# A change to a kernel

A Trainium2 kernel in Tile for eight cores. Each change is traced through the code before it is run; then its result is given, and at the end why.

## The inputs

From the reference program:

~~~python
D_MODEL = 2048
BATCH = 1
SEQ = 1024
DEPTH = 1
D_MIX = D_MODEL
D_HGRN = D_MIX // 2
D_GLA = D_MIX - D_HGRN
HGRN_DK = 128
HGRN_HEADS = D_HGRN // HGRN_DK
HGRN_DV = D_HGRN // HGRN_HEADS
GLA_HEADS = 4
GLA_DK_TOTAL = D_GLA // 2
GLA_DK = GLA_DK_TOTAL // GLA_HEADS
GLA_DV = D_GLA // GLA_HEADS
GLA_GATE_RANK = 16
GLA_GATE_TAU = 16.0
PLE_DIM = 256
CHUNK = 64
EPS = 1e-6
IN_SPLITS = [D_HGRN, D_HGRN, D_HGRN, D_HGRN,
             GLA_DK_TOTAL, GLA_DK_TOTAL, D_GLA, D_GLA,
             GLA_GATE_RANK]
D_IN = sum(IN_SPLITS)
kernel_name = "hgrn2_gla_parallel_heads_ple"
_drawn_inputs = setup_float32
def setup_float32(seed: int = 0) -> dict:
    key = jax.random.key(0)
    ks = jax.random.split(key, 16)
    f32 = jnp.float32
    nrm = lambda k, shape, s: (jax.random.normal(k, shape, f32) * s)
    gain = lambda k, shape: 1.0 + 0.02 * jax.random.normal(k, shape, f32)
    return {
        "x": jax.random.normal(ks[0], (BATCH, SEQ, D_MODEL), f32),
        "p": jax.random.normal(ks[1], (DEPTH, BATCH, SEQ, PLE_DIM), f32),
        "norm_mix_w": gain(ks[2], (DEPTH, D_MODEL)),
        "w_in": nrm(ks[3], (DEPTH, D_MODEL, D_IN), D_MODEL ** -0.5),
        "hgrn_lb": nrm(ks[4], (DEPTH + 1, D_HGRN), 0.1),
        "gla_gate_w2": nrm(ks[5], (DEPTH, GLA_GATE_RANK, GLA_DK_TOTAL), GLA_GATE_RANK ** -0.5),
        "gla_gate_b": nrm(ks[6], (DEPTH, GLA_DK_TOTAL), 0.01),
        "hgrn_norm_w": gain(ks[7], (DEPTH, D_HGRN)),
        "gla_norm_w": gain(ks[8], (DEPTH, D_GLA)),
        "w_out": nrm(ks[9], (DEPTH, D_MIX, D_MODEL), D_MIX ** -0.5),
        "ple_proj": nrm(ks[10], (DEPTH, PLE_DIM, D_MODEL), PLE_DIM ** -0.5),
        "ple_norm_w": gain(ks[11], (DEPTH, D_MODEL)),
        "ple_gate_norm_w": gain(ks[12], (DEPTH, D_MODEL)),
        "ple_gate_w": nrm(ks[13], (DEPTH, D_MODEL, D_MODEL), D_MODEL ** -0.5),
        "ple_gate_b": nrm(ks[14], (DEPTH, D_MODEL), 0.01),
        "final_norm_w": gain(ks[15], (D_MODEL,)),
    }
def setup_float32(seed=0):
    import zlib
    import numpy as np
    out = dict(_drawn_inputs(seed))
    spreads = {}
    factors = {'norm_mix_w': 3.28,
     'hgrn_lb': 8.0,
     'gla_gate_b': 30.002,
     'hgrn_norm_w': 86.989,
     'gla_norm_w': 91.462,
     'ple_norm_w': 200.0,
     'ple_gate_norm_w': 64.0,
     'ple_gate_b': 200.0,
     'final_norm_w': 20.712}
    for name, (base, spread) in spreads.items():
        noise = np.random.default_rng([zlib.crc32(name.encode()), seed]).standard_normal(out[name].shape)
        drawn = base * np.exp(spread * noise) if base else spread * noise
        out[name] = __import__('jax').numpy.asarray(drawn.astype(out[name].dtype))
    for name, factor in factors.items():
        out[name] = (out[name] * factor).astype(out[name].dtype)
    return out
def setup_inputs():
    return {k: jnp.asarray(v).astype(jnp.bfloat16) for k, v in setup_float32(0).items()}
~~~

## The kernel

This version passes the check below.

~~~python
from contextlib import ExitStack
import numpy as np
from concourse import bass, mybir
from concourse.libnrt import PhysicalAddress, get_dma_mask_from_physical, logical_to_physical_core_id
from concourse.kernels.custom_comms.operand import DstId, remote_transfer
BF = mybir.dt.bfloat16
F32 = mybir.dt.float32
U16 = mybir.dt.uint16
ACT = mybir.ActivationFunctionType
OP = mybir.AluOpType
AX = mybir.AxisListType
POOL = mybir.EngineType.Pool
SP = mybir.EngineType.SP
DVE = mybir.EngineType.DVE
PEE = mybir.EngineType.PE
ACTE = mybir.EngineType.Activation
RG = [list(range(8))]
D = 2048
KT = 16
EPS = 1e-6
SCALE = 128.0 ** -0.5
LEVELS = (2, 4, 8, 16, 32, 64)
T = 512
def input_shard_spec():
    return {"x": (None, "core_a", None), "p": (None, None, "core_a", None)}
def core_of(arm, r):
    pd = logical_to_physical_core_id(arm.logical - arm.logical % 8 + r, arm.node_id_4, trn_type="TRN2")
    return PhysicalAddress.from_phys(pd), get_dma_mask_from_physical(int(arm) % 128, pd)
def level_masks():
    j = np.arange(128)[:, None]
    i = np.arange(128)[None, :]
    ms = [((j // 2 == i // 2) & (j <= i))]
    for m in (2, 4, 8):
        ms.append(((j // (2 * m) == i // (2 * m)) & (j % (2 * m) < m))[:, (i[0] % (2 * m)) >= m])
    return np.concatenate([m.astype(np.float32) for m in ms], 1)
def halves(t, m):
    v = t.rearrange("p (n two m) -> p n two m", two=2, m=m)
    return v[:, :, 0, :], v[:, :, 1, :]
def kernel(tc, ins, outs):
    nc = tc.nc
    V, S, G, PE = nc.vector, nc.scalar, nc.gpsimd, nc.tensor
    x, out, w_in = ins["x"][0], outs[0][0], ins["w_in"][0]
    with (
        tc.sbuf_pool(name="big", bufs=1) as big,
        tc.sbuf_pool(name="one", bufs=1) as one,
        tc.sbuf_pool(name="two", bufs=2) as two,
        tc.psum_pool(name="pacc", bufs=3) as pacc,
        tc.psum_pool(name="ptp", bufs=2) as ptp,
        tc.psum_pool(name="psc", bufs=3) as psc,
        ExitStack() as order,
    ):
        def acc(shape=(128, 512), dt=F32):
            return pacc.tile(list(shape), dt, name="acc", tag="acc")
        def tps(shape, dt=BF):
            return ptp.tile(list(shape), dt, name="tp", tag="tp")
        def scb(shape=(128, 4, 128), dt=F32):
            return psc.tile(list(shape), dt, name="sc", tag="sc")
        WH, WG, GAT = 0, 32768, 32768 + 25152
        wf, wq, wi, wz = [big.tile([128, KT, 256], BF, name=f"wh{i}", offset=WH + 8192 * i) for i in range(4)]
        gv = big.tile([128, KT, 272], BF, name="gv", offset=WG)
        gkw = big.tile([128, KT, 128], BF, name="gkw", offset=WG + 8704)
        gqw = big.tile([128, KT, 128], BF, name="gqw", offset=WG + 12800)
        gz = big.tile([128, KT, 256], BF, name="gz", offset=WG + 16896)
        xt = [big.tile([128, D], BF, name=f"xt{i}", offset=GAT + 4096 * i) for i in range(4)]
        xs = [big.tile([128, D], BF, name=f"xs{i}", offset=GAT + 16384 + 4096 * i) for i in range(2)]
        idf = big.tile([128, 128], F32, name="idf", offset=GAT + 24576)
        mkf = big.tile([128, 320], F32, name="mkf", offset=GAT + 25088)
        po = big.tile([128, 4, 256], BF, name="po", offset=GAT + 26368)
        rsB = big.tile([128, T], F32, name="rsB", offset=GAT + 28416)
        UT = GAT + 33024
        uT = big.tile([128, KT, T], BF, name="uT", offset=UT)
        def wload(dst, col, n):
            nc.sync.dma_start(out=dst, in_=w_in[:, bass.ds(col, n)].rearrange("(k p) c -> p k c", p=128))
        def xload(i):
            nc.sync.dma_start(out=xt[i][:], in_=x[i * 128:(i + 1) * 128, :])
        ident_d = nc.inline_tensor(np.eye(128, dtype=np.float32), name="ident_f32")
        masks_d = nc.inline_tensor(level_masks(), name="masks_f32")
        nc.scalar.dma_start(out=idf[:], in_=ident_d[:, :])
        xload(0)
        hg = nc.partition_id() % 4
        warm = one.tile([1, 8], F32, name="warm")
        V.memset(warm[:], 0.0)
        ones = one.tile([128, 128], BF, name="ones")
        V.memset(ones[:], 1.0)
        rows = one.tile([16, 2, 128], BF, name="rows")
        w2 = one.tile([16, 128], BF, name="w2")
        def row(i, n, ap):
            nc.sync.dma_start(out=rows[i:i + n, 1, :], in_=ap.rearrange("(a p) -> a p", p=128))
        nc.scalar.dma_start(out=rows[:, 0, :], in_=ins["norm_mix_w"][0].rearrange("(a p) -> a p", p=128))
        S.activation(out=warm[:], in_=warm[:], func=ACT.Silu)
        wload(gv[:, :, 0:256], hg * 256 + 5120, 256)
        nc.sync.dma_start(out=gv[:, :, 256:272], in_=w_in[:, 7168:7184].rearrange("(k p) c -> p k c", p=128))
        xload(1)
        xload(2)
        xload(3)
        wload(wf[:], hg * 256 + 1024, 256)
        for a in range(2):
            row(4 + 2 * a, 2, ins["hgrn_lb"][a, bass.ds(hg * 256, 256)])
        row(8, 2, ins["hgrn_norm_w"][0, bass.ds(hg * 256, 256)])
        row(10, 2, ins["gla_norm_w"][0, bass.ds(hg * 256, 256)])
        row(12, 1, ins["gla_gate_b"][0, bass.ds(hg * 128, 128)])
        row(0, 4, ins["ple_gate_norm_w"][0, bass.ds(hg * 512, 512)])
        nc.sync.dma_start(out=w2[:], in_=ins["gla_gate_w2"][0, :, bass.ds(hg * 128, 128)])
        wload(wq[:], hg * 256, 256)
        wload(gkw[:], hg * 128 + 4608, 128)
        wload(gqw[:], hg * 128 + 4096, 128)
        nc.sync.dma_start(out=mkf[:], in_=masks_d[:, :])
        wload(wi[:], hg * 256 + 2048, 256)
        wload(wz[:], hg * 256 + 3072, 256)
        wload(gz[:], hg * 256 + 6144, 256)
        nc.sync.dma_start(out=po[:], in_=ins["p"][0, 0, :, :].rearrange("(b p) c -> p b c", p=128))
        plw = one.tile([128, 2, 512], BF, name="plw")
        nc.sync.dma_start(out=plw[:], in_=ins["ple_proj"][0, :, bass.ds(hg * 512, 512)].rearrange("(k p) c -> p k c", p=128))
        pnw = one.tile([128, 512], BF, name="pnw")
        nc.sync.dma_start(out=pnw[:], in_=ins["ple_norm_w"][0:1, bass.ds(hg * 512, 512)].to_broadcast((128, 512)))
        mhalf = one.tile([128, 4], F32, name="mhalf")
        G.memset(mhalf[:], -0.5)
        def rsqrt_into(dst, src):
            G.tensor_tensor(out=dst, in0=src, in1=mhalf[:, 0:src.shape[1]], op=OP.pow)
        ident = one.tile([128, 128], BF, name="ident")
        V.tensor_copy(out=ident[:], in_=idf[:])
        prf = one.tile([128, 32], F32, name="prf")
        def params(i, n):
            prp = tps((128, 16))
            PE.transpose(prp[:, 0:n], rows[0:n, i, :], ident[0:n, 0:n])
            V.tensor_copy(out=prf[:, 16 * i:16 * i + n], in_=prp[:, 0:n])
        params(0, 16)
        nmw, pgw, gb1 = prf[:, 0:16], prf[:, 16:20], prf[:, 28:29]
        vH = one.tile([128, 4, 256], BF, name="vH")
        vG = one.tile([128, 4, 256], BF, name="vG")
        sz = one.tile([128, 4, 512], BF, name="sz")
        st = one.tile([128, 4, 4], F32, name="st")
        def token_proj(i, w, c, n):
            ps = acc((128, n))
            for k in range(KT):
                PE.matmul(ps[:], lhsT=uT[:, k, i * 128:(i + 1) * 128], rhs=w[:, k, c:c + n], start=(k == 0), stop=(k == KT - 1))
            return ps
        def u_stat(i):
            s_ = st[:, i, :]
            S.activation(out=xs[i % 2][:], in_=xt[i][:], func=ACT.Square, scale=D ** -0.5, accum_out=s_[:, 0:1])
            G.tensor_scalar(out=s_[:, 2:3], in0=s_[:, 0:1], scalar1=EPS, scalar2=None, op0=OP.add)
            rsqrt_into(s_[:, 3:4], s_[:, 2:3])
        def u_make(i):
            for q2 in range(2):
                tp = scb((128, 8, 128), BF)
                for a in range(8):
                    k = q2 * 8 + a
                    PE.transpose(tp[:, a, :], xt[i][:, k * 128:(k + 1) * 128], ident[:])
                V.tensor_tensor(out=uT[:, q2 * 8:q2 * 8 + 8, i * 128:(i + 1) * 128], in0=tp[:], in1=nmw[:, q2 * 8:q2 * 8 + 8, None].to_broadcast((128, 8, 128)), op=OP.mult)
        with tc.manual_schedule(engines={DVE, POOL}):
            for i in range(4):
                u_stat(i)
                u_make(i)
            rs_p = tps((128, 4, 128), F32)
            for i in range(4):
                hi = two.tile([128, 128], BF, name="hi", tag="hi")
                lo = two.tile([128, 128], BF, name="lo", tag="lo")
                V.tensor_scalar(out=hi[:], in0=ident[:], scalar1=st[:, i, 3:4], scalar2=None, op0=OP.mult)
                V.scalar_tensor_tensor(out=lo[:], in0=ident[:], scalar=st[:, i, 3:4], in1=hi[:], op0=OP.mult, op1=OP.subtract)
                PE.matmul(rs_p[:, i, :], lhsT=ones[:], rhs=hi[:], start=True, stop=False)
                PE.matmul(rs_p[:, i, :], lhsT=ones[:], rhs=lo[:], start=False, stop=True)
        S.copy(out=rsB[:], in_=rs_p[:].rearrange("p a b -> p (a b)"))
        glr = one.tile([128, 4, 16], BF, name="glr")
        for i in range(4):
            ps = token_proj(i, gv, 0, 272)
            S.activation(out=vG[:, i, :], in_=ps[:, 0:256], func=ACT.Copy, scale=st[:, i, 3:4])
            S.activation(out=glr[:, i, :], in_=ps[:, 256:272], func=ACT.Copy, scale=st[:, i, 3:4])
        params(1, 13)
        dl = one.tile([128, 2], F32, name="dl")
        V.tensor_sub(out=dl[:], in0=prf[:, 20:22], in1=prf[:, 22:24])
        lb = one.tile([128, 2], F32, name="lb")
        S.activation(out=lb[:], in_=dl[:], func=ACT.Tanh, scale=0.5)
        V.tensor_scalar(out=lb[:], in0=lb[:], scalar1=0.5, scalar2=0.5, op0=OP.mult, op1=OP.add)
        c0 = one.tile([128, 2], F32, name="c0")
        V.tensor_scalar(out=c0[:], in0=lb[:], scalar1=0.5, scalar2=0.5, op0=OP.mult, op1=OP.add)
        c1 = one.tile([128, 2], F32, name="c1")
        V.tensor_scalar(out=c1[:], in0=lb[:], scalar1=-0.5, scalar2=0.5, op0=OP.mult, op1=OP.add)
        c1n = one.tile([128, 2], F32, name="c1n")
        V.tensor_scalar(out=c1n[:], in0=lb[:], scalar1=0.5, scalar2=-0.5, op0=OP.mult, op1=OP.add)
        nws = one.tile([128, 4], F32, name="nws")
        V.tensor_scalar(out=nws[:, 0:2], in0=prf[:, 26:28], scalar1=SCALE, scalar2=None, op0=OP.mult)
        V.tensor_scalar(out=nws[:, 2:4], in0=prf[:, 24:26], scalar1=SCALE, scalar2=None, op0=OP.mult)
        mk = one.tile([128, 128], U16, name="mk")
        G.tensor_copy(out=mk[:], in_=mkf[:, 0:128])
        mkl = one.tile([128, 3, 4, 64], U16, name="mkl")
        for a in range(3):
            G.tensor_copy(out=mkl[:, a, :, :], in_=mkf[:, None, 128 + 64 * a:192 + 64 * a].to_broadcast((128, 4, 64)))
        Kz = [[one.tile([128, T], BF, name=f"kz{i}{j}") for j in range(2)] for i in range(2)]
        for a in Kz:
            for b in a:
                G.memset(b[:], 0.0)
        Ab = [one.tile([128, 4, 128], BF, name=f"Ab{i}") for i in range(3)]
        for a in Ab:
            G.memset(a[:], 0.0)
        Qi = [one.tile([128, T], BF, name=f"Qi{i}") for i in range(3)]
        Sl = big.tile([128, 4, 512], F32, name="Sl", offset=WG)
        Sb = one.tile([128, 3, 512], BF, name="Sb")
        Sf = [one.tile([128, 256], BF, name=f"Sf{i}") for i in range(2)]
        Sin = [one.tile([128, 256], BF, name=f"Sin{i}") for i in range(2)]
        for s_ in Sin:
            G.memset(s_[:], 0.0)
        Pc = one.tile([128, 3, 4], F32, name="Pc")
        OFF = (256, 384, 0)
        DV = (128, 128, 256)
        def t16(name, bufs=2):
            return two.tile([128, T], BF, name=name, tag=name, bufs=bufs)
        def t32(name, bufs=2):
            return two.tile([128, T], F32, name=name, tag=name, bufs=bufs)
        def feat_proj(w, c):
            ps = acc()
            for k in range(KT):
                PE.matmul(ps[:], lhsT=w[:, k, c:c + 128], rhs=uT[:, k, :], start=(k == 0), stop=(k == KT - 1))
            return ps
        def ladder(hd, q, k, F, E, kz):
            kev, kod = Kz[kz]
            R = t32("R", 3)
            r = {}
            f0, f1 = halves(F[:], 1)
            r0, r1 = halves(R[:], 1)
            q0, q1 = halves(q[:], 1)
            k0, k1 = halves(k[:], 1)
            Q1 = t16("Q1")
            a0, a1 = halves(Q1[:], 1)
            if hd == 1:
                V.memset(r1, 1.0)
                S.copy(out=halves(kev[:], 1)[0], in_=k0)
                S.copy(out=halves(kod[:], 1)[1], in_=k1)
            else:
                G.memset(r1, 1.0)
                G.tensor_copy(out=halves(kev[:], 1)[0], in_=k0)
                G.tensor_copy(out=halves(kod[:], 1)[1], in_=k1)
            S.copy(out=a0, in_=q0)
            S.copy(out=r0, in_=f1)
            E.tensor_tensor(op=OP.mult, out=a1, in0=q1, in1=f1)
            E.tensor_tensor(op=OP.mult, out=f1, in0=f1, in1=f0)
            for m in LEVELS:
                X = t16(f"X{m}")
                x0, x1 = halves(X[:], m)
                f0, f1 = halves(F[:], m)
                r0, r1 = halves(R[:], m)
                q0, q1 = halves(q[:], m)
                k0, k1 = halves(k[:], m)
                n = T // (2 * m)
                E.tensor_tensor(op=OP.mult, out=x0, in0=k0, in1=r0)
                E.tensor_tensor(op=OP.mult, out=x1, in0=q1, in1=f1)
                E.tensor_tensor(op=OP.mult, out=r0, in0=r0, in1=f1[:, :, m - 1:m].to_broadcast((128, n, m)))
                E.tensor_tensor(op=OP.mult, out=f1, in0=f1, in1=f0[:, :, m - 1:m].to_broadcast((128, n, m)))
                r[m] = X
            Ks = t16("Ks")
            E.tensor_tensor(op=OP.mult, out=Ks[:], in0=k[:], in1=R[:])
            E.tensor_tensor(op=OP.mult, out=Qi[hd][:], in0=q[:], in1=F[:])
            E.tensor_copy(out=Pc[:, hd, 0:3], in_=F[:].rearrange("p (c t) -> p c t", t=128)[:, 0:3, 127])
            r.update(kev=kev, kod=kod, Q1=Q1, q=q, Ks=Ks, F=F)
            return r
        def state_gen(hd, r):
            dv = DV[hd]
            v = (vH[:, :, 0:128], vH[:, :, 128:256], vG[:])[hd]
            o = OFF[hd]
            kp = tps((128, 4, 128))
            for c in range(4):
                PE.transpose(kp[:, c, :], r["Ks"][:, c * 128:(c + 1) * 128], ident[:])
            kT = two.tile([128, 4, 128], BF, name="kT", tag="kT")
            S.copy(out=kT[:], in_=kp[:])
            yield
            yield
            for c2 in range(0, 4, 512 // dv):
                sp = scb((128, 512 // dv, dv))
                for c in range(c2, c2 + 512 // dv):
                    PE.matmul(sp[:, c - c2, :], lhsT=kT[:, c, :], rhs=v[:, c, :], start=True, stop=True)
                for c in range(c2, c2 + 512 // dv):
                    if c == 0:
                        V.tensor_copy(out=Sl[:, 0, o:o + dv], in_=sp[:, 0, :])
                    else:
                        V.scalar_tensor_tensor(out=Sl[:, c, o:o + dv], in0=Sl[:, c - 1, o:o + dv], scalar=r["F"][:, c * 128 + 127:c * 128 + 128], in1=sp[:, c - c2, :], op0=OP.mult, op1=OP.add)
                yield
            S.copy(out=Sf[0][:, o - 256:o - 256 + dv] if hd < 2 else Sf[1][:], in_=Sl[:, 3, o:o + dv])
            for c in (1, 2):
                (G if hd == 2 else V).tensor_tensor(op=OP.mult, out=Pc[:, hd, c:c + 1], in0=Pc[:, hd, c:c + 1], in1=Pc[:, hd, c - 1:c])
        def carry(hd):
            o, dv = OFF[hd], DV[hd]
            si = Sin[1][:] if hd == 2 else Sin[0][:, o - 256:o - 256 + dv]
            for c in range(3):
                V.scalar_tensor_tensor(out=Sb[:, c, o:o + dv], in0=si, scalar=Pc[:, hd, c:c + 1], in1=Sl[:, c, o:o + dv], op0=OP.mult, op1=OP.add)
        def score_gen(hd, r):
            A = Ab[hd]
            ch = [slice(c * 128, (c + 1) * 128) for c in range(4)]
            ps = scb()
            for c in range(4):
                PE.matmul(ps[:, c, :], lhsT=r["kev"][:, ch[c]], rhs=r["Q1"][:, ch[c]], start=True, stop=False)
                PE.matmul(ps[:, c, :], lhsT=r["kod"][:, ch[c]], rhs=r["q"][:, ch[c]], start=False, stop=True)
            V.copy_predicated(out=A[:], mask=mk[:, None, :].to_broadcast((128, 4, 128)), data=ps[:])
            yield
            for i, m in enumerate(LEVELS):
                ps = scb((128, 4, 64))
                for c in range(4):
                    PE.matmul(ps[:, c, :].rearrange("p (n m) -> p n m", m=m), lhsT=r[m][:, ch[c]], rhs=halves(r[m][:, ch[c]], m)[1], start=True, stop=True)
                if m < 16:
                    V.copy_predicated(out=A[:].rearrange("p c (n two m) -> p (c n) two m", two=2, m=m)[:, :, 1, :],
                                      mask=mkl[:, i, :, :].rearrange("p c (n m) -> p (c n) m", m=m), data=ps[:].rearrange("p c (n m) -> p (c n) m", m=m))
                else:
                    for n in range(64 // m):
                        b = 2 * m * n
                        S.copy(out=A[b:b + m, :, b + m:b + 2 * m], in_=ps[b:b + m, :, m * n:m * n + m])
                yield
        def feat_gen(w, c, done):
            ps = acc()
            for k in range(KT):
                PE.matmul(ps[:], lhsT=w[:, k, c:c + 128], rhs=uT[:, k, :], start=(k == 0), stop=(k == KT - 1))
                yield
            done(ps)
        def token_gen(i, w, n, done):
            ps = acc((128, n))
            for k in range(KT):
                PE.matmul(ps[:], lhsT=uT[:, k, i * 128:(i + 1) * 128], rhs=w[:, k, 0:n], start=(k == 0), stop=(k == KT - 1))
                yield
            done(ps)
        def weave(main, side=(), every=4):
            side = iter(side)
            for n, _ in enumerate(main):
                if n % every == every - 1:
                    next(side, None)
            for _ in side:
                pass
        def part(main, side, every):
            for n, _ in enumerate(main):
                if n % every == every - 1:
                    next(side, None)
        order.enter_context(tc.manual_schedule(engines={PEE}))
        glrT = one.tile([16, T], BF, name="glrT")
        gF = t32("F", 3)
        def gate_gen():
            glrT_p = tps((16, T))
            for i in range(4):
                PE.transpose(glrT_p[:, i * 128:(i + 1) * 128], glr[:, i, :], ident[:])
            S.copy(out=glrT[:], in_=glrT_p[:])
            yield
            yield
            lg = acc()
            PE.matmul(lg[:], lhsT=w2[:], rhs=glrT[:], start=True, stop=True)
            ab, mx, mn = [big.tile([128, T], F32, name=f"gt{i}", offset=GAT + 16384 + 2048 * i) for i in range(3)]
            gb1n = one.tile([128, 1], F32, name="gb1n")
            V.tensor_scalar(out=gb1n[:], in0=gb1, scalar1=-1.0, scalar2=None, op0=OP.mult)
            S.activation(out=ab[:], in_=lg[:], func=ACT.Abs, bias=gb1)
            S.activation(out=mx[:], in_=lg[:], func=ACT.Relu, scale=-1.0, bias=gb1n[:])
            S.activation(out=ab[:], in_=ab[:], func=ACT.Exp, scale=-1.0)
            S.activation(out=ab[:], in_=ab[:], func=ACT.Ln, bias=1.0)
            G.tensor_tensor(out=mn[:], in0=mx[:], in1=ab[:], op=OP.add)
            S.activation(out=gF[:], in_=mn[:], func=ACT.Exp, scale=-1.0 / 16.0)
            yield
        pT = one.tile([128, 2, 512], BF, name="pT")
        def pt_gen():
            pT_p = scb((128, 2, 512), BF)
            for a in range(2):
                for b in range(4):
                    PE.transpose(pT_p[:, a, b * 128:(b + 1) * 128], po[:, b, a * 128:(a + 1) * 128], ident[:])
                yield
            S.copy(out=pT[:], in_=pT_p[:])
        Fh = [t32("F", 3) for _ in range(2)]
        kk = [t16("k", 3) for _ in range(3)]
        qq = [t16("q", 3) for _ in range(3)]
        def put_f(hd):
            def done(ps):
                th = fth
                V.tensor_mul(out=th[:], in0=ps[:], in1=rsB[:])
                S.activation(out=th[:], in_=th[:], func=ACT.Tanh, scale=0.5)
                S.activation(out=Fh[hd][:], in_=th[:], func=ACT.Identity, scale=c1[:, hd:hd + 1], bias=c0[:, hd:hd + 1])
                S.activation(out=kk[hd][:], in_=th[:], func=ACT.Identity, scale=c1n[:, hd:hd + 1], bias=c1[:, hd:hd + 1])
            return done
        def put(dst, i, func=ACT.Copy):
            return lambda ps: S.activation(out=dst, in_=ps[:], func=func, scale=st[:, i, 3:4])
        qtmp = big.tile([128, T], F32, name="qtmp", offset=GAT + 22528)
        fth = big.tile([128, T], F32, name="fth", offset=GAT + 30464)
        def put_q(dst):
            def done(ps):
                V.tensor_mul(out=qtmp[:], in0=ps[:], in1=rsB[:])
                S.activation(out=dst, in_=qtmp[:], func=ACT.Silu)
            return done
        def put_k(dst):
            return lambda ps: V.tensor_mul(out=dst, in0=ps[:], in1=rsB[:])
        weave(feat_gen(wf, 0, put_f(0)), gate_gen(), 4)
        weave(feat_gen(wq, 0, put_q(qq[0][:])))
        lad = {0: ladder(0, qq[0], kk[0], Fh[0], V, 0)}
        weave(feat_gen(gkw, 0, put_k(kk[2][:])))
        weave(feat_gen(gqw, 0, put_k(qq[2][:])))
        lad[2] = ladder(2, qq[2], kk[2], gF, G, 1)
        weave(feat_gen(wf, 128, put_f(1)), pt_gen(), 8)
        sg = score_gen(0, lad[0])
        part(feat_gen(wq, 128, put_q(qq[1][:])), sg, 4)
        for i in range(4):
            part(token_gen(i, wi, 256, put(vH[:, i, :], i)), sg, 4)
        lad[1] = ladder(1, qq[1], kk[1], Fh[1], V, 0)
        Yb = [one.tile([128, 4, 512], BF, name=f"Yb{b}") for b in range(4)]
        Hb = [one.tile([128, 4, 516], U16, name=f"Hb{b}") for b in range(4)]
        gat = [big.tile([128, 8, 516], U16, name=f"gat{b}", offset=GAT + 8256 * b) for b in range(4)]
        with tc.collective(replica_groups=RG, shared_outs=[t[:] for t in (*Sin, *Yb, *Hb, *gat)], sems=14) as cc:
            def send_state(i):
                for arm in tc.SwitchCoreId([POOL], n=512):
                    me = arm.logical % 8
                    if me < 4:
                        pa, m = core_of(arm, me + 4)
                        cc.remote_dma(Sin[i][:], Sf[i][:], remote_sem=cc.sems[i], pid=pa.pnc, routing_id=pa.rid, dma_engine_mask=m)
                    else:
                        cc.wait_entry_barrier(synchronizes=[])
                        cc.wait_inc(cc.sems[i], 8, acquire=[Sin[i][:]])
            def share(sem, src, dst):
                for arm in tc.SwitchCoreId([POOL], n=512):
                    me = arm.logical % 8
                    tr = []
                    for d in range(4):
                        pa, m = core_of(arm, me - me % 4 + d)
                        assert m == 0xFFFF
                        tr.append(remote_transfer(dst_ids=[DstId(rid=pa.rid, pnc=pa.pnc)], dma_engine_mask=0xF << (4 * d),
                                                  remote_sem=cc.sems[sem].sem, src=src[:], dst=dst[:, me % 4, :]))
                    cc.remote_dma_fused(tr)
                cc.wait_inc(cc.sems[sem], 16, acquire=[dst[:]])
            wo = big.tile([128, KT, 512], BF, name="wo", offset=WH)
            nc.sync.dma_start(out=wo[:], in_=ins["w_out"][0, :, bass.ds(hg * 512, 512)].rearrange("(k p) c -> p k c", p=128))
            sl_at, wg_at, wz_at, ut_at = [WG], [WG + 8192], [WG + 16896], [UT]
            def late(at, shape, dt, name):
                n = int(np.prod(shape[1:])) * (4 if dt == F32 else 2)
                t = big.tile(list(shape), dt, name=name, offset=at[0])
                at[0] += (n + 31) // 32 * 32
                return t
            rot = {}
            def spin(name, dt=BF, n=512, at=None, bufs=2):
                if name not in rot:
                    rot[name] = [0, [late(at or wg_at, (128, n), dt, f"{name}{i}") for i in range(bufs)]]
                r_ = rot[name]
                r_[0] += 1
                return r_[1][r_[0] % len(r_[1])]
            xq = late(wg_at, (128, 4, 512), BF, "xq")
            nc.sync.dma_start(out=xq[:], in_=x[:, bass.ds(hg * 512, 512)].rearrange("(b p) c -> p b c", p=128))
            def z_gen(i, w, o):
                return token_gen(i, w, 256, put(sz[:, i, o:o + 256], i, ACT.Silu))
            weave(z_gen(0, wz, 256), state_gen(0, lad[0]), 4)
            weave(z_gen(1, wz, 256), state_gen(2, lad[2]), 4)
            send_state(1)
            weave(z_gen(2, wz, 256), state_gen(1, lad[1]), 4)
            send_state(0)
            sg = score_gen(1, lad[1])
            part(z_gen(3, wz, 256), sg, 4)
            gw = big.tile([128, KT, 512], BF, name="gw", offset=WH + 16384)
            nc.sync.dma_start(out=gw[:], in_=ins["ple_gate_w"][0, :, bass.ds(hg * 512, 512)].rearrange("(k p) c -> p k c", p=128))
            part(z_gen(0, gz, 0), sg, 4)
            sg2 = score_gen(2, lad[2])
            zg = z_gen(1, gz, 0)
            for g_ in (sg, sg2):
                for _ in g_:
                    for _ in range(3):
                        next(zg, None)
            for _ in zg:
                pass
            for hd in (2, 0, 1):
                carry(hd)
            def ro_mm(b):
                o = scb((128, 512))
                bs = slice(b * 128, (b + 1) * 128)
                for n, hd in enumerate((2, 0, 1)):
                    os_ = slice(OFF[hd], OFF[hd] + DV[hd])
                    v = (vH[:, b, 0:128], vH[:, b, 128:256], vG[:, b, :])[hd]
                    if b == 0:
                        s_prev = Sin[1][:] if hd == 2 else Sin[0][:, OFF[hd] - 256:OFF[hd] - 256 + DV[hd]]
                    else:
                        s_prev = Sb[:, b - 1, os_]
                    PE.matmul(o[:, os_], lhsT=Ab[hd][:, b, :], rhs=v, start=(n == 0), stop=False, skip_group_check=True)
                    PE.matmul(o[:, os_], lhsT=Qi[hd][:, bs], rhs=s_prev, start=False, stop=True, skip_group_check=True)
                ss = two.tile([128, 4], F32, name="ss", tag="ss")
                sq = spin("sq")
                for hd in range(3):
                    os_ = slice(OFF[hd], OFF[hd] + DV[hd])
                    S.activation(out=sq[:, os_], in_=o[:, os_], func=ACT.Square, scale=SCALE / DV[hd] ** 0.5, accum_out=ss[:, hd:hd + 1])
                G.tensor_scalar(out=ss[:, 0:3], in0=ss[:, 0:3], scalar1=EPS, scalar2=None, op0=OP.add)
                rs = two.tile([128, 4], F32, name="rs", tag="rs", bufs=3)
                rsqrt_into(rs[:, 0:3], ss[:, 0:3])
                return o, rs
            def ro_y(b, o, rs):
                y = spin("y", bufs=4)
                for hd in range(3):
                    os_ = slice(OFF[hd], OFF[hd] + DV[hd])
                    V.scalar_tensor_tensor(out=y[:, os_], in0=o[:, os_], scalar=rs[:, hd:hd + 1], in1=sz[:, b, os_], op0=OP.mult, op1=OP.mult)
                ys[b] = y
            def send_y(b, y):
                tp = tps((128, 4, 128))
                for j in range(4):
                    PE.transpose(tp[:, j, :], y[:, j * 128:(j + 1) * 128], ident[:])
                ym = spin("ym")
                V.tensor_tensor(out=ym[:].rearrange("p (j t) -> p j t", j=4), in0=tp[:], in1=nws[:, :, None].to_broadcast((128, 4, 128)), op=OP.mult)
                yms[b] = ym
            def share_y(b):
                share(2 + b, yms[b], Yb[b])
            ys = {}
            yms = {}
            er = late(sl_at, (128, 4, 512), BF, "er")
            gbb = late(ut_at, (128, 512), BF, "gbb")
            nc.sync.dma_start(out=gbb[:], in_=ins["ple_gate_b"][0:1, bass.ds(hg * 512, 512)].to_broadcast((128, 512)))
            fnw = late(ut_at, (128, 512), BF, "fnw")
            nc.sync.dma_start(out=fnw[:], in_=ins["final_norm_w"][bass.ds(hg * 512, 512)].rearrange("(a d) -> a d", a=1).to_broadcast((128, 512)))
            Hm = [late(ut_at, (128, 516), U16, f"Hm{b}") for b in range(4)]
            def e_mm(b):
                ps = acc()
                for a in range(2):
                    PE.matmul(ps[:], lhsT=pT[:, a, b * 128:(b + 1) * 128], rhs=plw[:, a, :], start=(a == 0), stop=(a == 1))
                sq = spin("sq")
                S.activation(out=sq[:], in_=ps[:], func=ACT.Square, accum_out=Hm[b][:, 514:516].bitcast(F32))
                return ps
            def e_out(b, ps):
                V.scalar_tensor_tensor(out=er[:, b, :], in0=ps[:], scalar=0.5, in1=pnw[:], op0=OP.mult, op1=OP.mult)
            with tc.manual_schedule(engines={PEE, DVE, POOL, ACTE}):
                zg = z_gen(2, gz, 0)
                for _ in range(9):
                    next(zg)
                r0 = ro_mm(0)
                for _ in zg:
                    pass
                r1 = ro_mm(1)
                ro_y(0, *r0)
                zg = z_gen(3, gz, 0)
                for _ in range(13):
                    next(zg)
                send_y(0, ys[0])
                share_y(0)
                for _ in zg:
                    pass
                r2 = ro_mm(2)
                ro_y(1, *r1)
                r3 = ro_mm(3)
                e0 = e_mm(0)
                e1 = e_mm(1)
                send_y(1, ys[1])
                share_y(1)
                ro_y(2, *r2)
                e_out(0, e0)
                e2 = e_mm(2)
                send_y(2, ys[2])
                share_y(2)
                ro_y(3, *r3)
                e_out(1, e1)
                e_out(2, e2)
            hf = [late(ut_at, (128, 512), F32, f"hf{b}") for b in range(4)]
            def w_out(b):
                ps = acc()
                for s in range(4):
                    for j in range(4):
                        k = 8 + 2 * s + j if j < 2 else 2 * s + j - 2
                        PE.matmul(ps[:], lhsT=Yb[b][:, s, j * 128:(j + 1) * 128], rhs=wo[:, k, :], start=(s + j == 0), stop=(s + j == 6))
                        yield
                V.tensor_add(out=hf[b][:], in0=ps[:], in1=xq[:, b, :])
            def share_h(b):
                hb = spin("hb", at=ut_at, bufs=1)
                V.tensor_copy(out=hb[:], in_=hf[b][:])
                sq = spin("sq")
                S.activation(out=sq[:], in_=hf[b][:], func=ACT.Square, accum_out=Hm[b][:, 512:514].bitcast(F32))
                tp = tps((128, 4, 128))
                for j in range(4):
                    PE.transpose(tp[:, j, :], hb[:, j * 128:(j + 1) * 128], ident[:])
                V.tensor_tensor(out=Hm[b][:, 0:512].bitcast(BF).rearrange("p (j t) -> p j t", j=4), in0=tp[:], in1=pgw[:, :, None].to_broadcast((128, 4, 128)), op=OP.mult)
                share(6 + b, Hm[b], Hb[b])
            def gate_mm(b):
                ps = acc()
                for s in range(4):
                    for j in range(4):
                        PE.matmul(ps[:], lhsT=Hb[b][:, s, j * 128:(j + 1) * 128].bitcast(BF), rhs=gw[:, 4 * s + j, :], start=(s + j == 0), stop=(s + j == 6))
                return ps
            def gate_sums(b):
                sm = two.tile([128, 4], F32, name="sm", tag="sm")
                sums = Hb[b][:].rearrange("p s f -> p (s f)").bitcast(F32).rearrange("p (s f) -> p f s", s=4)[:, 256:258, :]
                V.reduce_sum(out=sm[:, 0:2], in_=sums, axis=AX.X)
                V.tensor_scalar(out=sm[:, 0:2], in0=sm[:, 0:2], scalar1=1.0 / D, scalar2=EPS, op0=OP.mult, op1=OP.add)
                rsqrt_into(sm[:, 2:4], sm[:, 0:2])
                return sm
            def gate_e(b, sm):
                e2 = spin("e2", at=wz_at)
                V.tensor_scalar(out=e2[:], in0=er[:, b, :], scalar1=sm[:, 3:4], scalar2=None, op0=OP.mult)
                return e2
            def gate_tanh(b, sm, ps):
                lgt = spin("lgt", F32, at=wz_at)
                V.scalar_tensor_tensor(out=lgt[:], in0=ps[:], scalar=sm[:, 2:3], in1=gbb[:], op0=OP.mult, op1=OP.add)
                S.activation(out=lgt[:], in_=lgt[:], func=ACT.Tanh, scale=0.5)
                return lgt
            def gate_mm2(b, ps, c):
                for s in range(4):
                    for j in range(4):
                        PE.matmul(ps[:], lhsT=Hb[b][:, s, j * 128:(j + 1) * 128].bitcast(BF), rhs=gw[:, 4 * s + j, c:c + 256], start=(s + j == 0), stop=(s + j == 6))
            def gate_last(b, sm, e2, pss):
                cs = [slice(0, 256), slice(256, 512)]
                lgt = [spin("lgt", F32, at=wz_at) for _ in range(2)]
                for c in range(2):
                    V.scalar_tensor_tensor(out=lgt[c][:, 0:256], in0=pss[c][:], scalar=sm[:, 2:3], in1=gbb[:, cs[c]], op0=OP.mult, op1=OP.add)
                    S.activation(out=lgt[c][:, 0:256], in_=lgt[c][:, 0:256], func=ACT.Tanh, scale=0.5)
                finish(1, ("D", 0, 4), ("SP", 0, 4), ("A", 4, 6))
                for c in range(2):
                    V.scalar_tensor_tensor(out=lgt[c][:, 0:256], in0=lgt[c][:, 0:256], scalar=1.0, in1=e2[:, cs[c]], op0=OP.add, op1=OP.mult)
                for c in range(2):
                    V.tensor_add(out=hf[b][:, cs[c]], in0=hf[b][:, cs[c]], in1=lgt[c][:, 0:256])
                total(2)
                send_g(b)
            def gate_out(b, e2, lgt):
                V.scalar_tensor_tensor(out=lgt[:], in0=lgt[:], scalar=1.0, in1=e2[:], op0=OP.add, op1=OP.mult)
                V.tensor_add(out=hf[b][:], in0=hf[b][:], in1=lgt[:])
                if b > 0:
                    total(b - 1)
                send_g(b)
            def send_g(b):
                sq = spin("sq")
                om = spin("om", U16, 516, at=wz_at)
                S.activation(out=sq[:], in_=hf[b][:], func=ACT.Square, scale=D ** -0.5, accum_out=om[:, 512:514].bitcast(F32))
                V.tensor_mul(out=om[:, 0:512].bitcast(BF), in0=hf[b][:], in1=fnw[:])
                for arm in tc.SwitchCoreId([POOL], n=512):
                    me = arm.logical % 8
                    pa, m = core_of(arm, 0)
                    cc.remote_dma(gat[b][:, me, 0:514], om[:, 0:514], remote_sem=cc.sems[10 + b], pid=pa.pnc, routing_id=pa.rid, dma_engine_mask=m)
            fss = {}
            def total(b):
                fss[b] = fs = two.tile([128, 8], F32, name="fs", tag="fs")
                for arm in tc.SwitchCoreId([POOL, DVE] if b == 3 else [POOL], n=512):
                    if arm.logical % 8 == 0:
                        cc.wait_inc(cc.sems[10 + b], 4 * 16 + 4 * 8, acquire=[gat[b][:]])
                        v = gat[b][:].rearrange("p r f -> p (r f)").bitcast(F32).rearrange("p (q s f) -> p q s f", q=2, s=4)[:, :, :, 256]
                        if b < 3:
                            f4 = fs[:, 0:4].rearrange("p (q s) -> p q s", q=2)
                            G.tensor_tensor(out=f4, in0=v[:, :, 0:2], in1=v[:, :, 2:4], op=OP.add)
                            G.tensor_tensor(out=fs[:, 4:6], in0=f4[:, :, 0], in1=f4[:, :, 1], op=OP.add)
                            G.tensor_scalar(out=fs[:, 4:6], in0=fs[:, 4:6], scalar1=EPS, scalar2=None, op0=OP.add)
                        else:
                            V.reduce_sum(out=fs[:, 4:6], in_=v, axis=AX.X)
                            V.tensor_scalar(out=fs[:, 4:6], in0=fs[:, 4:6], scalar1=EPS, scalar2=None, op0=OP.add)
                        rsqrt_into(fs[:, 6:8], fs[:, 4:6])
            def finish(b, *work):
                engs = sorted({{"D": DVE, "A": ACTE, "SP": SP, "AQ": ACTE}[w[0]] for w in work}, key=str)
                for arm in tc.SwitchCoreId(engs, n=512):
                    if arm.logical % 8 == 0:
                        for e, lo, hi in work:
                            q = lo // 4
                            g4 = gat[b][:, lo:hi, 0:512].bitcast(BF)
                            f = fss[b][:, 6 + q:7 + q]
                            if e == "A":
                                S.activation(out=g4, in_=g4, func=ACT.Copy, scale=f)
                            elif e == "D":
                                V.tensor_scalar(out=g4, in0=g4, scalar1=f, scalar2=None, op0=OP.mult)
                            else:
                                (nc.sync if e == "SP" else nc.scalar).dma_start(out=out[512 * q + 128 * b:512 * q + 128 * b + 128, :].rearrange("p (r f) -> p r f", f=512), in_=g4)
            w = w_out(0)
            for _ in range(6):
                next(w)
            send_y(3, ys[3])
            share_y(3)
            weave(w)
            weave(w_out(1))
            e_out(3, e_mm(3))
            share_h(0)
            weave(w_out(2))
            share_h(1)
            weave(w_out(3))
            share_h(2)
            ps = gate_mm(0)
            share_h(3)
            with tc.manual_schedule(engines={PEE, DVE, POOL, ACTE}):
                sm = gate_sums(0)
                e2 = gate_e(0, sm)
                for b in range(3):
                    if b < 2:
                        ps1 = gate_mm(b + 1)
                    else:
                        ps1 = [acc((128, 256)) for _ in range(2)]
                        for c in range(2):
                            gate_mm2(3, ps1[c], 256 * c)
                    lgt = gate_tanh(b, sm, ps)
                    ps, sm = ps1, gate_sums(b + 1)
                    if b == 2:
                        finish(0, ("A", 0, 2), ("D", 2, 4), ("SP", 0, 4), ("A", 4, 6))
                    gate_out(b, e2, lgt)
                    e2 = gate_e(b + 1, sm)
                    if b == 2:
                        finish(0, ("D", 6, 8), ("SP", 4, 8))
                gate_last(3, sm, e2, ps)
                finish(1, ("D", 6, 8), ("SP", 4, 8))
                finish(2, ("D", 0, 4), ("SP", 0, 4), ("D", 4, 6), ("A", 6, 8), ("SP", 4, 8))
                total(3)
                finish(3, ("D", 0, 4), ("SP", 0, 4), ("A", 4, 6), ("D", 6, 8), ("AQ", 4, 8))
~~~

## The check

Each version is built for the chip and then run in the instruction-level simulator with its race detector on. The run must end, and the outputs must be finite and agree with the reference within bounds. A version can fail by a data race, a semaphore race, a deadlock, NaN or inf, wrong values, a read of memory that it has not written, or a refusal by the build. The simulator fills memory that was never written with NaN and refuses most reads of bytes that still belong to an earlier tile. Tile gives a tile its slot at its first write; tiles of one tag take their slots in the order in which the code first writes them, while other ready work may be reordered; a deadlock over slots is found when the kernel is built. The race detector takes semaphore waits and drains, with what follows from them, as order. Queue order serves between TensorE's matmuls and transposes, except in the row-tile case below; on another engine it does not order a compute instruction's write after an earlier compute instruction's read, whatever the distance. It also counts as data races, when nothing orders them, two engines on one PSUM bank and 32-partition quadrant, reads included; two matmuls from different row tiles of one tiling mode into one bank and quadrant; and two Pool instructions in which different Q7 cores both read or both write the same 16 partitions, the cores being counted from each operand's start partition. A wait on an engine's compute instruction covers its earlier compute instructions. Most reads of SBUF or PSUM bytes last written under another tensor's name are refused, padding included.

## Change 1, to the kernel above

~~~diff
--- before.py
+++ after.py
@@ -1,4 +1,5 @@
 from contextlib import ExitStack
+from itertools import chain
 import numpy as np
 from concourse import bass, mybir
 from concourse.libnrt import PhysicalAddress, get_dma_mask_from_physical, logical_to_physical_core_id
@@ -88,9 +89,10 @@
             nc.sync.dma_start(out=rows[i:i + n, 1, :], in_=ap.rearrange("(a p) -> a p", p=128))
         nc.scalar.dma_start(out=rows[:, 0, :], in_=ins["norm_mix_w"][0].rearrange("(a p) -> a p", p=128))
         S.activation(out=warm[:], in_=warm[:], func=ACT.Silu)
-        wload(gv[:, :, 0:256], hg * 256 + 5120, 256)
+        xload(1)
+        for a in range(2):
+            nc.sync.dma_start(out=gv[:, 8 * a:8 * a + 8, 0:256], in_=w_in[1024 * a:1024 * a + 1024, bass.ds(hg * 256 + 5120, 256)].rearrange("(k p) c -> p k c", p=128))
         nc.sync.dma_start(out=gv[:, :, 256:272], in_=w_in[:, 7168:7184].rearrange("(k p) c -> p k c", p=128))
-        xload(1)
         xload(2)
         xload(3)
         wload(wf[:], hg * 256 + 1024, 256)
@@ -438,18 +440,17 @@
             weave(z_gen(2, wz, 256), state_gen(1, lad[1]), 4)
             send_state(0)
             sg = score_gen(1, lad[1])
-            part(z_gen(3, wz, 256), sg, 4)
+            part(z_gen(3, wz, 256), sg, 3)
             gw = big.tile([128, KT, 512], BF, name="gw", offset=WH + 16384)
             nc.sync.dma_start(out=gw[:], in_=ins["ple_gate_w"][0, :, bass.ds(hg * 512, 512)].rearrange("(k p) c -> p k c", p=128))
-            part(z_gen(0, gz, 0), sg, 4)
-            sg2 = score_gen(2, lad[2])
-            zg = z_gen(1, gz, 0)
-            for g_ in (sg, sg2):
-                for _ in g_:
-                    for _ in range(3):
-                        next(zg, None)
-            for _ in zg:
-                pass
+            zg = chain(*(z_gen(i, gz, 0) for i in range(4)))
+            def fill(n):
+                for _ in range(n):
+                    next(zg, None)
+            for _ in sg:
+                fill(3)
+            for _ in score_gen(2, lad[2]):
+                fill(2)
             for hd in (2, 0, 1):
                 carry(hd)
             def ro_mm(b):
@@ -506,21 +507,15 @@
             def e_out(b, ps):
                 V.scalar_tensor_tensor(out=er[:, b, :], in0=ps[:], scalar=0.5, in1=pnw[:], op0=OP.mult, op1=OP.mult)
             with tc.manual_schedule(engines={PEE, DVE, POOL, ACTE}):
-                zg = z_gen(2, gz, 0)
-                for _ in range(9):
-                    next(zg)
+                fill(9)
                 r0 = ro_mm(0)
-                for _ in zg:
-                    pass
+                fill(8)
                 r1 = ro_mm(1)
                 ro_y(0, *r0)
-                zg = z_gen(3, gz, 0)
-                for _ in range(13):
-                    next(zg)
+                fill(12)
                 send_y(0, ys[0])
                 share_y(0)
-                for _ in zg:
-                    pass
+                fill(3)
                 r2 = ro_mm(2)
                 ro_y(1, *r1)
                 r3 = ro_mm(3)
@@ -531,6 +526,7 @@
                 ro_y(2, *r2)
                 e_out(0, e0)
                 e2 = e_mm(2)
+                fill(64)
                 send_y(2, ys[2])
                 share_y(2)
                 ro_y(3, *r3)
~~~

### Trace

1. The hunks in order.
 - Import of `chain`: host Python only.
 - `xload(1)` moves ahead of the `gv` load, and that load becomes two DMAs, each of 8 of the 16 k slabs.
 - `part(z_gen(3, wz, 256), sg, 3)`: head 1's scores advance every third matmul instead of every fourth.
 - The four `gz` projections become one chained iterator `zg`, drawn by `fill(n)`; touches `gz`, `sz`, tag `acc`.
 - In the manual block, the loops that draw from `zg` become `fill(9)`, `fill(8)`, `fill(12)`, `fill(3)`.
 - `fill(64)` is added after `e_mm(2)`; touches `acc` and the lifetime of `gz`.

2. The `gv` load. For a=0, rows 0..1023 go to slabs 0..7; for a=1, rows 1024..2047 go to slabs 8..15. Each source view is `(k p) c -> p k c` with 8 slabs of 128 partitions, and the destination is [128, 8, 256]. The column is still `hg * 256 + 5120`. Columns 256:272 keep their own DMA. Every byte of `gv` has one writer before `token_proj` reads it. Closed.

3. Generator counts. `token_gen` yields after each of 16 matmuls and runs `done` on the next draw. In the chain, draw 17 runs block 0's `done` and also issues block 1's k=0. Draws 33 and 49 do the same for blocks 1 and 2, and draw 65 runs block 3's `done`.

4. Draw totals. `score_gen` yields 7 times. With `every=3` over 16 matmuls, `sg` advances at n=2, 5, 8, 11, 14, so five times. Two yields remain, giving `fill(3)` twice = 6; head 2 gives `fill(2)` seven times = 14. Total 20 at the carries. Then 29 before `ro_mm(0)`, 37 before `ro_mm(1)`, 49 before `send_y(0)`, 52 before `ro_mm(2)`, and the end only at `fill(64)`.

5. Does each `ro_y` find its `sz`? Block 0 is written at draw 17, and `ro_y(0)` comes after 37. Block 1 is written at 33, and `ro_y(1)` comes after 52. Block 2 is written at 49, before `ro_y(2)`. Block 3 is written inside `fill(64)`, before `ro_y(3)`. All in order.

6. Do the `acc` banks suffice? At draw 49 block 3 takes one of three slots and keeps it through `e_mm(0)` and `e_mm(1)`, which take the other two. `e_mm(2)` needs one; `e_out(0, e0)` stands before it in the code and frees e0. With slots taken from a free pool, `e_mm(2)` uses that one and block 3 finishes afterwards. No cycle from the tag alone.

7. The lifetime of `gz` has grown, so which tiles lie on its bytes? `gz` is at WG+16896, 8192 bytes, to WG+25088. The `late` allocator on `wg_at` starts at WG+8192: `xq` 4096 bytes, to 12288; two `sq` of 1024, to 14336; four `y`, to 18432; two `ym`, to 20480. So `y` index 2 spans 16384..17408, `y` index 3 spans 17408..18432, and the `ym` pair spans 18432..20480. These overlap `gz`.

8. Which of them is used when? `spin` increments before indexing. The first `ym` is index 1, WG+19456..20480, that is `gz` slabs k=5 and 6. `ys[0]` is `y` index 1, 15360..16384, clear of `gz`. `ys[1]` is `y` index 2, whose bytes 16896..17408 are slab k=0.

9. The version before. `send_y(0)` wrote `ym` after 13 draws of block 3, with k=13..15 still to come. That write on VectorE had to await the last reader of `gz`, since a tile's release depends on all its accessors. TensorE's remaining queue there was `for _ in zg: pass` directly after the transposes of `send_y(0)`, which need only `ys[0]`. TensorE could therefore reach k=15 with no help from VectorE, `gz` was released, and `ym` proceeded.

10. The version after. At `send_y(0)`, 49 draws are done, so block 3 has issued only k=0; `fill(3)` adds k=1..3. TensorE's order, fixed by `manual_schedule`, is then `ro_mm(2)`, `ro_mm(3)`, `e_mm(0)`, `e_mm(1)`, the transposes of `send_y(1)`, `e_mm(2)`, and only then k=4..15 inside `fill(64)`.

11. VectorE's order, also fixed, is `ro_y(0)`, the `ym` multiply of `send_y(0)`, `ro_y(1)`, the `ym` multiply of `send_y(1)`, `ro_y(2)`, `e_out(0)`. Can the first `ym` write go? It lands on `gz` slabs 5 and 6, whose block-3 matmuls k=5 and 6 are still unissued. It must await `gz`'s release, hence k=15 in `fill(64)`.

12. Can TensorE reach `fill(64)` meanwhile? The transposes `PE.transpose(tp[:, j, :], y[:, ...], ident[:])` of `send_y(1)` read `ys[1]`, which `ro_y(1)` writes on VectorE behind the stuck `ym` multiply. So `send_y(1)` waits on `ro_y(1)`, that on the first `ym`, that on `gz`'s last matmul, and that stands behind `send_y(1)` on TensorE. The ring is closed. `e_mm(2)` also needs `e_out(0)`, further behind on VectorE, which is a second ring.

13. Does any escape exist through reordering? TensorE and VectorE are both among the engines of the manual block, so neither `fill(64)` nor `ro_y(1)` may move. Even with `ym` aside, `ro_y(1)` itself writes `y` index 2 over slab 0 of the still live `gz`, and the same ring follows.

14. Could the overlap instead be granted early, giving a read of foreign bytes? That would put `ym` over slabs 5 and 6 before matmuls k=5 and 6 read them, which fails as a read of another tile's data. The release rule makes waiting the expected behaviour, and some of the later `wz_at` tiles, laid over bytes of `y` and `ym`, depend on that same waiting.

15. Weighing. The load split, the `sz` order and the `acc` count close. The delayed tail of block 3 keeps `gz` alive past writes that reuse its bytes, on every schedule permitted. The forecast is a deadlock, most likely found when the kernel is built; a refused read is the lesser alternative.

Verdict before the run: it deadlocks (chance of passing: 4 in 100).

### Result

The version deadlocked.

~~~text
concourse.bass_interp.DeadlockException: Deadlock detected!
Tile gbb_2666 (needed by I-2667, InstDMACopy from kernel.py::496) is waiting for a slot of tag 'offset=90944 bytes=1024 bufs=1 align_bytes=32' of pool 'big' (bufs=1); live tiles on the bytes of that tag's free slots: uT_130.
Tile ym1_2752 (needed by I-2753, InstTensorTensor from kernel.py::488) is waiting for a slot of tag 'offset=52224 bytes=1024 bufs=1 align_bytes=32' of pool 'big' (bufs=1); live tiles on the bytes of that tag's free slots: gz_119.
Tile Hm0_2670 (needed by I-3305, InstActivation from kernel.py::505) is waiting for a slot of tag 'offset=92992 bytes=1056 bufs=1 align_bytes=32' of pool 'big' (bufs=1); live tiles on the bytes of that tag's free slots: uT_130.
If tiles on the same bytes must be live at the same time, give one of them other bytes, for example with offset= or a larger ring window.
Core 0, ins I-2669, InstDMACopy from kernel.py::498 deadlocked waiting for instruction I-2667, InstDMACopy from kernel.py::496 to start in instruction I-2669
Core 0, ins I-2754, BassTileSwitchBlock from kernel.py::408 deadlocked waiting for instruction I-2753, InstTensorTensor from kernel.py::488 to complete in instruction I-2754
Core 0, ins I-3267, InstRemoteWaitInc from kernel.py::417 deadlocked waiting for instruction I-3112, InstRemoteDMAHostgenTriggerAnt from kernel.py::416 to start in instruction I-3267
Core 0, ins I-3267, InstRemoteWaitInc from kernel.py::417 deadlocked waiting for instruction I-2810, InstRemoteDMAHostgenTriggerAnt from kernel.py::416 to start in instruction I-3267
~~~

## Trying a fix

Steps 10 to 12 found this: the message's `ym1_2752` waits for `gz_119`, still read by `fill(64)`. `gbb_2666` and `Hm0_2670` wait for `uT_130`, which the same last matmuls read. The late `fill(64)` is the fault; it must precede the transposes of `send_y(1)`.

~~~diff
--- before.py
+++ after.py
@@ -520,4 +520,5 @@
                 ro_y(1, *r1)
                 r3 = ro_mm(3)
+                fill(64)
                 e0 = e_mm(0)
                 e1 = e_mm(1)
@@ -527,5 +528,4 @@
                 e_out(0, e0)
                 e2 = e_mm(2)
-                fill(64)
                 send_y(2, ys[2])
                 share_y(2)
~~~

After 52 draws, `fill(64)` issues k=4..15 and the last `done`. Before it, `ro_mm(3)` needs only the `sc` slot that `ro_y(0)` frees, and `ro_y(0)` stands ahead of the first `ym` write. So `gz` and `uT` are released without VectorE passing that write. Block 3's `acc` bank is freed before `e_mm(2)`, and `sz` is written before `ro_y(3)`. A hidden fault in another changed order remains possible, but none shows in the counts. Chance of passing: 88 in 100.

The patched version passed the check.

The run confirms that ending block 3 before `e_mm(0)` cures the fault; nothing was run on a chip. The patch gives up the last hunk's placing: k=4..15 no longer follow `e_mm(2)`. "must precede the transposes of `send_y(1)`" holds only while the offsets stay; other bytes for `y`, `ym` and `Hm` would also do. "needs only the `sc` slot" is short: `ro_mm(3)` also reads `Sb`, written earlier on VectorE.

## Why change 1 failed

The deciding rule comes from the message: a tile waits for its slot while a live tile holds the bytes. It closes one more ring beside the two of step 12, through `uT`, which neither the trace nor the try describes.

I-3305, by its line and tile the Square of `e_mm(0)`, writes `Hm0`. Block 3, e0 and e1 hold the three `acc` slots, so `e_mm(2)` needs e0 released. The Square reads e0 but waits for `uT`, whose last readers stand behind `e_mm(2)` on TensorE.

Before the change `for _ in zg` ended block 3 ahead of `ro_mm(2)`, and so ahead of `send_y(1)` and of each `e_mm`. The patch restores that order for those two and leaves `ro_mm(2)` and `ro_mm(3)` in front of the last matmuls.

On a chip. The build stops while the instructions are being ordered, so no program exists and nothing reaches a chip.

The trace in hindsight. The forecast of a deadlock at the build was right, and steps 10 to 12 decided it. Step 6 is false: "`e_out(0, e0)` stands before it in the code and frees e0". The Square in `e_mm` reads e0 too, and it waits for `uT`. Step 15 repeats the slip: "the `acc` count close". No step weighed `uT`, which `gbb` and `Hm` overlay, so the ring through `uT` was missed. The result settles step 14's doubt: the build waits and no foreign bytes are read. The patched version moves the draws and leaves the overlaps in place, so that wait still guards them.

To carry over. When matmuls of a projection are put off past later work on fixed-order engines, list every tile placed at an offset over the projection's operands, weights and activations alike, and check that none is first written by work which the put-off matmuls stand behind, directly or through another engine's wait.
